# A change to a kernel

A Trainium2 kernel in raw Bass for eight cores. Each change is traced through the code before it is run; then its result is given, and at the end why.

## The inputs

From the reference program:

~~~python
D_MODEL = 1024
BATCH = 16
SEQ = 2048
DEPTH = 2
GRID_W = 64
CTX_LEN = 256
N_EVEN = (DEPTH + 1) // 2
N_ODD = DEPTH // 2
A_WIDTH = D_MODEL // 2
DIFF_HEADS = 4
DIFF_DH = 64
DIFF_VDIM = 2 * DIFF_DH
DIFF_QK = DIFF_HEADS * 2 * DIFF_DH
B_WIDTH = DIFF_HEADS * DIFF_VDIM
EVEN_IN = 3 * A_WIDTH + 2 * DIFF_QK + B_WIDTH
EVEN_MIX = A_WIDTH + B_WIDTH
C_WIDTH = D_MODEL // 2
C_GROUPS = 4
C_GROUP_DIM = C_WIDTH // C_GROUPS
NA_HEADS = 8
NA_DH = 64
D_WIDTH = NA_HEADS * NA_DH
ODD_IN = C_WIDTH + 3 * D_WIDTH
ODD_MIX = C_WIDTH + D_WIDTH
NA_KR_MAX = 8
NA_KC = 16
D_FF = 2816
N_EXPERTS = 8
TOP_K = 2
D_FF_EXPERT = 3584
ROPE_THETA = 10000.0
LN_EPS = 1e-5
RMS_EPS = 1e-5
Q_BLOCK = 128
NEG_INF = -1e30
DEEPNORM_ALPHA = (2 * DEPTH) ** 0.25
DEEPNORM_BETA = (8 * DEPTH) ** -0.25
kernel_name = 'hybrid_diffusion_conv_diffattn_fnet_natten_moe'
def setup_inputs(seed: int = 0) -> dict:
    key = jax.random.key(seed)
    ks = jax.random.split(key, 32)
    d = D_MODEL
    beta = DEEPNORM_BETA
    def nrm(k, shape, scale):
        return jax.random.normal(k, shape, jnp.float32) * scale
    return {
        'x': nrm(ks[0], (BATCH, SEQ, d), 1.0),
        'c': nrm(ks[1], (BATCH, d), 1.0),
        'ctx': nrm(ks[2], (BATCH, CTX_LEN, d), 1.0),
        'c_ctx': nrm(ks[3], (d,), 1.0),
        'w_mod': nrm(ks[4], (DEPTH, d, 6 * d), d ** -0.5),
        'b_mod': nrm(ks[5], (DEPTH, 6 * d), 0.02),
        'ln_g': 1.0 + nrm(ks[6], (DEPTH, 2, d), 0.02),
        'ln_b': nrm(ks[7], (DEPTH, 2, d), 0.02),
        'e_w_in': nrm(ks[8], (N_EVEN, d, EVEN_IN), d ** -0.5),
        'e_conv': nrm(ks[9], (N_EVEN, 3, A_WIDTH), 3 ** -0.5),
        'e_lam_q1': nrm(ks[10], (N_EVEN, DIFF_DH), 0.1),
        'e_lam_k1': nrm(ks[11], (N_EVEN, DIFF_DH), 0.1),
        'e_lam_q2': nrm(ks[12], (N_EVEN, DIFF_DH), 0.1),
        'e_lam_k2': nrm(ks[13], (N_EVEN, DIFF_DH), 0.1),
        'e_subln_g': 1.0 + nrm(ks[14], (N_EVEN, DIFF_VDIM), 0.02),
        'e_w_o': nrm(ks[15], (N_EVEN, EVEN_MIX, d), beta * EVEN_MIX ** -0.5),
        'e_ffn_gate': nrm(ks[16], (N_EVEN, d, D_FF), d ** -0.5),
        'e_ffn_up': nrm(ks[17], (N_EVEN, d, D_FF), d ** -0.5),
        'e_ffn_down': nrm(ks[18], (N_EVEN, D_FF, d), beta * D_FF ** -0.5),
        'o_w_in': nrm(ks[19], (N_ODD, d, ODD_IN), d ** -0.5),
        'o_rpb': nrm(ks[20], (N_ODD, NA_HEADS, 2 * NA_KR_MAX - 1, 2 * NA_KC - 1), 0.1),
        'o_w_o': nrm(ks[21], (N_ODD, ODD_MIX, d), beta * ODD_MIX ** -0.5),
        'o_router': nrm(ks[22], (N_ODD, d, N_EXPERTS), d ** -0.5),
        'o_exp_gate': nrm(ks[23], (N_ODD, N_EXPERTS, d, D_FF_EXPERT), d ** -0.5),
        'o_exp_up': nrm(ks[24], (N_ODD, N_EXPERTS, d, D_FF_EXPERT), d ** -0.5),
        'o_exp_down': nrm(ks[25], (N_ODD, N_EXPERTS, D_FF_EXPERT, d), beta * D_FF_EXPERT ** -0.5),
    }
~~~

## The kernel

This version passes the check below. Parts that the changes do not touch are left out, as marked.

~~~python
import contextlib
import itertools
import math
import numpy as np
import ml_dtypes
import concourse.bass as bass
import concourse.mybir as mybir
from concourse.ap import AP
from concourse.bass_utils import run_bass_kernel_spmd
F32 = mybir.dt.float32
BF16 = mybir.dt.bfloat16
I32 = mybir.dt.int32
# ... lines 13 to 26 left out
LAM_INIT0 = 0.8 - 0.6 * math.exp(-0.3 * 0)
D_FF = 2816
N_EXP = 8
D_FFE = 3584
GRID_W = 64
CHE = D_FFE // 128
NGRP = CHE // 4
TM = 512
MAXROW = 4096 + TM
class Sched:
    ENGS = ("pe", "act", "dve", "pool", "sp")
    def __init__(self, nc):
# ... lines 39 to 51 stand in the diff
    def end_capture(self):
        c = self.ops
        self.ops = self._stack.pop()
        return c
    def extend_interleaved(self, lists):
        n = max(len(l) for l in lists)
        for i in range(n):
            for l in lists:
                if i < len(l):
                    self.ops.append(l[i])
    def barrier(self, fn):
        self.ops.append(dict(eng="dve", fn=fn, reads=(), writes=(), dma=False, semkey=None,
                             barrier=True))
    def run(self):
        nc = self.nc
        ops = self.ops
        n = len(ops)
# ... lines 69 to 76 left out
        for i, o in enumerate(ops):
            if not o["dma"] and not o["barrier"]:
                last_any[o["eng"]] = i
            if o["barrier"]:
                keep = set(last_on_eng.values()) | set(dma_since_barrier)
                if last_barrier is not None:
# ... lines 83 to 101 left out
            for w in wr:
                if w in last_w:
                    d.add((last_w[w], "waw"))
                for q in readers.get(w, ()):
# ... lines 106 to 112 left out
            for (j, kind) in d:
                if j == i:
                    continue
                pj = ops[j]
# ... lines 117 to 119 left out
                if pj["eng"] == o["eng"]:
                    if o["eng"] == "pe":
# ... lines 122 to 125 left out
            if o.get("pace") in last_any:
                keep.add(last_any[o["pace"]])
            if o.get("free"):
# ... lines 129 to 132 left out
            if last_barrier is not None:
# ... lines 134 to 137 left out
            else:
                last_on_eng[o["eng"]] = i
        needed = [False] * n
        for i in range(n):
            for j in deps[i]:
                needed[j] = True
        sig = [None] * n
        cnt = {}
        for i, o in enumerate(ops):
            if o["dma"]:
                key = ("dma", o["semkey"])
                cnt[key] = cnt.get(key, 0) + 16
                sig[i] = (key, cnt[key], 16)
            elif needed[i]:
# ... lines 152 to 157 stand in the diff
        for i, o in enumerate(ops):
            e = o["eng"]
            w = {}
            for j in deps[i]:
                key, val, _ = sig[j]
                if val > w.get(key, 0):
                    w[key] = val
            for key, val in w.items():
                if key[0] == "dma" and issued.get(key, 0) > val and not (o["dma"] and ("dma", o["semkey"]) == key):
                    print("SCHED WARNING: partial DMA-sem wait", key, val, issued[key], "op", i, o["eng"])
            if o["dma"]:
                issued[("dma", o["semkey"])] = sig[i][1]
            wl = []
            for key, val in w.items():
                if waited[e].get(key, 0) >= val:
                    continue
                waited[e][key] = val
                wl.append((key, val))
            streams[e].append((i, wl))
        with contextlib.ExitStack() as st:
            sems = {}
            for s in sig:
                if s is not None and s[0] not in sems:
                    sems[s[0]] = st.enter_context(nc.semaphore("s%d" % len(sems)))
            self.n_sems = len(sems)
            block = st.enter_context(nc.Block())
            def make(engname):
                def emit(eng, items, mode):
                    for (i, wl) in items:
# ... lines 187 to 193 stand in the diff
                        inst = fn(eng) if fn is not None else eng.nop()
# ... lines 195 to 215 stand in the diff
            block.vector(make("dve"))
            block.gpsimd(make("pool"))
            block.sync(make("sp"))
def host_consts():
    c = {}
    c["ident"] = np.eye(128, dtype=np.float32).astype(ml_dtypes.bfloat16)
    c["ones"] = np.ones((128, 128), dtype=np.float32).astype(ml_dtypes.bfloat16)
    t = np.arange(L, dtype=np.int32)
    row = (t // GRID_W).astype(np.float32)
    col = (t % GRID_W).astype(np.float32)
    nf = 16
    inv = (np.float32(10000.0) ** (-np.arange(nf, dtype=np.float32) / np.float32(nf))).astype(np.float32)
# ... lines 228 to 247 left out
    vi = vf[:, 3:12, :].copy()
# ... lines 249 to 253 left out
CONST_DT = dict(ident=BF16, ones=BF16, ropec=BF16, ropes=BF16, dft_cl=BF16, dft_sl=BF16,
                dft_cc=BF16, dft_sc=BF16, namask=F32, trist=BF16)
W_SHAPES = dict(
# ... lines 257 to 264 left out
class K:
    def __init__(self, NB=2, stop=None, dumps=()):
# ... lines 267 to 272 left out
        self.S = Sched(nc)
# ... lines 274 to 278 left out
        for k, shp in W_SHAPES.items():
            T[k] = nc.dram_tensor(k, list(shp), F32, kind="ExternalInput")
        T["wgu"] = nc.dram_tensor("wgu", [N_EXP * NGRP, 128, 8192], F32, kind="ExternalInput")
        T["wdn"] = nc.dram_tensor("wdn", [N_EXP * 2, 128, CHE * 512], F32, kind="ExternalInput")
        T["wgub"] = nc.dram_tensor("wgub", [N_EXP * NGRP * 128 * 16384], U8, kind="Internal")
        T["wdnb"] = nc.dram_tensor("wdnb", [N_EXP * 2 * 128 * CHE * 1024], U8, kind="Internal")
        self.NTM = (NB * L * 2 - N_EXP) // TM + N_EXP
        T["hs"] = nc.dram_tensor("hs", [N_EXP * MAXROW * D * 2], U8, kind="Internal")
        T["ys"] = nc.dram_tensor("ys", [self.NTM * TM, D], F32, kind="Internal")
# ... lines 288 to 296 left out
        for k, v in hc.items():
# ... lines 298 to 322 left out
    def dump(self, name, ap, shape, dt, reads):
# ... lines 324 to 327 left out
        self.S.dma("sp", lambda e, t=t, ap=ap: e.dma_start(out=t.ap(), in_=ap), reads=reads,
                   writes=[("dbg", name)], semkey=("dbg", name))
        self.final_reads.append(("dbg", name))
    def phase_barrier(self):
        bt = self.bar_tile
        self.S.barrier(lambda e: e.memset(bt[:, 0:1], 0.0))
    def build(self):
        nc = self.nc
        S = self.S
        self.final_reads = []
        with contextlib.ExitStack() as st:
# ... lines 339 to 341 left out
            self.psum = st.enter_context(nc.psum_tensor("psum", [128, 8, 512], F32))
            self.ident = st.enter_context(nc.sbuf_tensor("ident_sb", [128, 128], BF16))
            self.ones = st.enter_context(nc.sbuf_tensor("ones_sb", [128, 128], BF16))
            self.bar_tile = st.enter_context(nc.sbuf_tensor("bar", [128, 4], F32))
            self.small = st.enter_context(nc.sbuf_tensor("small", [128, 64], F32))
            NG = self.NB * 4
# ... lines 348 to 367 left out
            self.iot = st.enter_context(nc.sbuf_tensor("iot", [128, 32], F32))
# ... lines 369 to 371 left out
            S.dma("sp", lambda e: e.dma_start(out=self.ident[:], in_=T["ident"].ap()), writes=["ident"], semkey="c_ident")
            S.dma("sp", lambda e: e.dma_start(out=self.ones[:], in_=T["ones"].ap()), writes=["ones"], semkey="c_ones")
            S.dma("sp", lambda e: e.dma_start(out=self.trist[:], in_=T["trist"].ap()), writes=["trist"], semkey="c_trist")
            self.phase_mod()
            self.moe_init()
            for b in range(self.NB):
                if self.stop == "mod":
                    break
                self.layer0(b)
                if self.stop and self.stop.startswith("l0"):
                    continue
                self.layer1(b)
            if not self.stop:
                self.moe()
# ... lines 386 to 391 stand in the diff
    def mod_list(self, i, ngs, offs, obm, omo, bank):
        S, T, R = self.S, self.T, self.R
        ps = self.psum
        nw = len(offs)
        wm = [self.view(o, (8, 512), F32) for o in offs]
        bms = [self.view(obm + j * 2048, (512,), F32) for j in range(2)]
        mos = [self.view(omo + j * 2048, (512,), F32) for j in range(2)]
        def load(n):
            ng, k = ngs[n], n % nw
            wsrc = T["w_mod"].ap()[i].rearrange("(k p) n -> p k n", p=128)[:, :, ng * 512:(ng + 1) * 512]
            S.dma("sp", lambda e: e.dma_start(out=wm[k], in_=wsrc), writes=[("wm", k)], semkey=("wm", k))
        def bload(n):
            ng, k = ngs[n], n % 2
            S.dma("sp", lambda e: e.dma_start(out=bms[k][0:R, :], in_=flat_ap(T["b_mod"], i * 6144 + ng * 512, [[0, R], [1, 512]])),
                  writes=[("bmod", k)], semkey=("bmod", k))
        def group(n):
            ng, w, bm, mo, k2 = ngs[n], wm[n % nw], bms[n % 2], mos[n % 2], n % 2
            def mm(e):
# ... lines 410 to 412 left out
            S.op("pe", mm, reads=["scT", ("wm", n % nw)], writes=[("ps", bank)])
            S.op("dve", lambda e: e.tensor_tensor(out=mo[0:R, :], in0=ps[0:R, bank, :], in1=bm[0:R, :], op=ALU.add),
                 reads=[("ps", bank), ("bmod", k2)], writes=[("mo", k2)])
            if ng // 2 in (1, 4):
                S.op("dve", lambda e: e.tensor_scalar(out=mo[0:R, :], in0=mo[0:R, :], scalar1=1.0, scalar2=None, op0=ALU.add),
                     reads=[("mo", k2)], writes=[("mo", k2)])
# ... lines 419 to 422 left out
            S.dma("sp", lambda e: e.dma_start(out=T["modv"].ap()[i][:, ng * 512:(ng + 1) * 512], in_=mo[0:R, :]),
                  reads=[("mo", k2)], writes=[("modv", i, ng)], semkey=("modv", k2))
# ... lines 425 to 436 left out
    def phase_mod(self):
        S, T, R, NB = self.S, self.T, self.R, self.NB
# ... lines 439 to 441 left out
        for r in range(R):
# ... lines 443 to 446 left out
            S.dma("sp", lambda e, src=src, r=r: e.dma_start(out=cT[:, :, r:r + 1], in_=src,
# ... lines 448 to 452 left out
        S.ops.extend(ml[0])
        sm = self.small
        lq = self.view(1024, (4, 64), F32)
        for n_, nm in enumerate(("e_lam_q1", "e_lam_k1", "e_lam_q2", "e_lam_k2")):
            S.dma("sp", lambda e, n_=n_, nm=nm: e.dma_start(out=lq[0:1, n_, :], in_=T[nm].ap()),
                  writes=[("lq", n_)], semkey=("lq", n_))
        junk = self.view(2048, (64,), F32)
        for h_ in range(2):
            S.op("dve", lambda e, h_=h_: e.tensor_tensor(out=junk[0:1, :], in0=lq[0:1, 2 * h_, :], in1=lq[0:1, 2 * h_ + 1, :], op=ALU.mult),
                 reads=[("lq", 2 * h_), ("lq", 2 * h_ + 1)], writes=["junk"])
            S.op("dve", lambda e, h_=h_: e.reduce_sum(out=sm[0:1, h_:h_ + 1], in_=junk[0:1, :], axis=AX.X),
                 reads=["junk"], writes=[("sm", h_)])
# ... lines 465 to 470 left out
        S.dma("sp", lambda e: e.dma_start(out=T["lamd"].ap()[0:1, 0:1], in_=sm[0:1, 5:6]),
              reads=[("sm", 5)], writes=["lamd"], semkey="lamd")
        S.dma("sp", lambda e: e.dma_start(out=sm[:, 8:9], in_=flat_ap(T["lamd"], 0, [[0, 128], [1, 1]])),
              reads=["lamd"], writes=["neglam"], semkey="neglam")
        S.dma("sp", lambda e: e.dma_start(out=sm[:, 10:11], in_=flat_ap(T["e_subln_g"], 0, [[1, 128], [1, 1]])),
# ... lines 476 to 478 left out
        for l in ml[1:]:
            S.ops.extend(l)
        self.dump("small", sm[:, :], (128, 64), F32, ["gsc", "neglam"])
    def bc_load(self, slot_ap, key, layer, row, j):
        T = self.T
        src = flat_ap(T["modv"], (layer * self.R + row) * 6144 + j * 1024, [[0, 128], [1, 1024]])
        self.S.dma("sp", lambda e: e.dma_start(out=slot_ap, in_=src), reads=[("modv", layer, 2 * j), ("modv", layer, 2 * j + 1)],
                   writes=[key], semkey=key)
    def bc_load_ln(self, slot_ap, key, name, layer, s):
        T = self.T
        src = flat_ap(T[name], (layer * 2 + s) * 1024, [[0, 128], [1, 1024]])
        self.S.dma("sp", lambda e: e.dma_start(out=slot_ap, in_=src), writes=[key], semkey=key)
    def modulate_transpose(self, xt, xkey, sc, sckey, sh, shkey, tmp, tmpkey, hb, hbkey, t, banks, h32=None, h32key=None):
        S = self.S
        ps = self.psum
        S.op("dve", lambda e: e.tensor_tensor(out=tmp, in0=xt, in1=sc, op=ALU.mult),
             reads=[xkey, sckey], writes=[tmpkey])
        if h32 is None:
            S.op("dve", lambda e: e.tensor_tensor(out=hb, in0=tmp, in1=sh, op=ALU.add),
                 reads=[tmpkey, shkey], writes=[hbkey])
        else:
            S.op("dve", lambda e: e.tensor_tensor(out=h32, in0=tmp, in1=sh, op=ALU.add),
                 reads=[tmpkey, shkey], writes=[h32key])
            S.op("act", lambda e: e.copy(out=hb, in_=h32), reads=[h32key], writes=[hbkey])
        for half in range(2):
            bank = banks[half]
            def tr(e, half=half, bank=bank):
                for kk in range(4):
                    k = half * 4 + kk
                    ins = e.matmul(ps[:, bank, kk * 128:(kk + 1) * 128], hb[:, k * 128:(k + 1) * 128],
                                   self.ident[:, :], start=True, stop=True)
                return ins
# ... lines 511 to 518 left out
        S = self.S
# ... lines 520 to 537 left out
        if val not in self._eps:
# ... lines 539 to 572 left out
def _tm_tile(self, b, layer, t, mode, wr_b=None, wo=None):
    S, T = self.S, self.T
    ps = self.psum
# ... lines 576 to 586 left out
    S.dma("sp", lambda e: e.dma_start(out=X, in_=src), reads=rk, writes=[kX], semkey=kX)
# ... lines 588 to 641 left out
    for half in range(2):
        bank = min(2 * r + half, 2) if (mode == "s3" and layer == 0) else 2 * r + half
        def tr(e, half=half, bank=bank):
            for kk in range(4):
                k = half * 4 + kk
                ins = e.matmul(ps[:, bank, kk * 128:(kk + 1) * 128], hb[:, k * 128:(k + 1) * 128], self.ident[:, :], start=True, stop=True)
            return ins
# ... lines 649 to 655 left out
def _tm_phase(self, b, layer, mode, wr_b=None, wo=None):
    S = self.S
# ... lines 658 to 686 left out
    S = self.S
# ... lines 688 to 701 left out
    S = self.S
# ... lines 703 to 715 left out
def _precast(self, n):
    S, T = self.S, self.T
    ngu = N_EXP * NGRP
    nd = N_EXP * 2
    for _ in range(n):
# ... lines 721 to 724 left out
        if i >= nd:
            i -= nd
            S.dma("pool", lambda e, i=i: e.dma_start(out=T["wgub"].ap().bitcast(BF16)[i * 1048576:(i + 1) * 1048576].rearrange("(a b) -> a b", b=2048),
                                                     in_=T["wgu"].ap()[i].rearrange("p (a b) -> (p a) b", b=2048)),
                  writes=[("wgub", i)], semkey="pc", free=True, pace="pe")
        else:
            j = i
            S.dma("pool", lambda e, j=j: e.dma_start(out=T["wdnb"].ap().bitcast(BF16)[j * (CHE * 65536):(j + 1) * (CHE * 65536)].rearrange("(a b) -> a b", b=1792),
                                                     in_=T["wdn"].ap()[j].rearrange("p (a b) -> (p a) b", b=1792)),
                  writes=[("wdnb", j)], semkey="pc", free=True, pace="pe")
K.precast = _precast
def _proj_fm(self, wst, wkeys, t0, size, bank):
    ps = self.psum
    def mm(e):
# ... lines 739 to 745 left out
    S = self.S
# ... lines 747 to 774 left out
def _l0_proj(self, b):
    S, T = self.S, self.T
    ps = self.psum
# ... lines 778 to 803 left out
    S.dma("sp", lambda e: e.dma_start(out=ropec, in_=T["ropec"].ap()), writes=["ropec"], semkey="ropec")
    S.dma("sp", lambda e: e.dma_start(out=ropes, in_=T["ropes"].ap()), writes=["ropes"], semkey="ropes")
    for c0 in (0, 257, 258, 2307):
        S.op("dve", lambda e, c0=c0: e.memset(ubuf[:, c0:c0 + 1], 0.0), writes=[("upad", c0)])
    def wload(dst, key, t0, n):
        S.dma("pool", lambda e: e.dma_start(out=dst.rearrange("p t k c -> p t (k c)"), in_=wt[t0:t0 + n].rearrange("t p f -> p t f")),
              writes=[key], semkey=key)
# ... lines 811 to 814 left out
        bank = t % 4
# ... lines 816 to 825 left out
    def proj(w, wkey, which, t0, size, bank):
        def mm(e):
# ... lines 828 to 835 left out
    def q_unit(hd, ti):
        t0, size = TOK_TILES[ti]
        w, wk = wqk[hd % 2], ("wqk", hd % 2)
# ... lines 839 to 848 left out
        for i, (bk, tab, tk) in enumerate(((bA, co, "ropec"), (bA, si, "ropes"), (bB, si, "ropes"), (bB, co, "ropec"))):
# ... lines 850 to 869 left out
    def c_conv(j, ti):
        t0, size = TOK_TILES[ti]
        w, wk = wcv[j % 2], ("wcv", j % 2)
# ... lines 873 to 886 left out
    def c_unit(j, ti):
        t0, size = TOK_TILES[ti]
        w, wk = wcv[j % 2], ("wcv", j % 2)
# ... lines 890 to 926 left out
def _l0_attn(self, b):
    S, T = self.S, self.T
    ps = self.psum
# ... lines 930 to 977 left out
    def front(n):
# ... lines 979 to 989 left out
        def mm(e):
# ... lines 991 to 1013 left out
    def rest(n):
        kind, g, kb = seq[n]
        for fn in events.pop(n, ()):
# ... lines 1017 to 1023 left out
        def mm(e):
# ... lines 1025 to 1069 left out
    en = [0]
# ... lines 1071 to 1092 left out
    S, T = self.S, self.T
    ps = self.psum
# ... lines 1095 to 1131 left out
def _router_tile(self, h32, hkey, wr_b, lt, junk, junkkey, r):
    S = self.S
    ps = self.psum
# ... lines 1135 to 1139 left out
    for half in range(2):
        bank = 4 + 2 * r + half
        def trl(e, half=half, bank=bank):
# ... lines 1143 to 1151 left out
    def mml(e):
        n_ = 0
# ... lines 1154 to 1163 left out
def _moe_init(self):
    S = self.S
    S.op("dve", lambda e: e.memset(self.rmask[:, :, :], 1.0), writes=["rmask"])
    S.op("dve", lambda e: e.memset(self.rmask[:, :, 0:1], 0.0), reads=["rmask"], writes=["rmask"])
    for e_ in range(N_EXP):
        S.op("dve", lambda e, e_=e_: e.memset(self.ebase[:, e_:e_ + 1], float(e_ * MAXROW)), writes=[("ebase", e_)])
    S.op("dve", lambda e: e.tensor_copy(out=self.rpos[:, :], in_=self.ebase[:, :]),
         reads=[("ebase", e_) for e_ in range(N_EXP)], writes=["rpos"])
    for i in range(32):
        S.op("dve", lambda e, i=i: e.memset(self.iot[:, i:i + 1], float(i)), writes=[("iot", i)])
    S.op("dve", lambda e: e.memset(self.zt[:, :], 0.0), writes=["zfill"])
def _pad_rows(self):
    S, T = self.S, self.T
    ps = self.psum
# ... lines 1178 to 1182 left out
    for j in range(4):
        S.op("dve", lambda e, j=j: e.tensor_scalar(out=pu[:, j, :], in0=pf, scalar1=float(j * 128), scalar2=None, op0=ALU.add), reads=["rpad"], writes=[("rpu", j)])
# ... lines 1185 to 1193 left out
def _route_group(self, b, g):
    S, T = self.S, self.T
    ps = self.psum
# ... lines 1197 to 1250 left out
def _moe_table(self):
    S = self.S
# ... lines 1253 to 1260 left out
    S.op("dve", lambda e: e.tensor_scalar(out=n, in0=n, scalar1=float(TM - 1), scalar2=None, op0=ALU.add), reads=["mt", "mcnt"], writes=["mt"])
    S.op("dve", lambda e: e.tensor_copy(out=ti[:, 0, 0:8], in_=n), reads=["mt"], writes=["mti"])
    S.op("dve", lambda e: e.tensor_scalar(out=ti[:, 0, 8:16], in0=ti[:, 0, 0:8], scalar1=int(math.log2(TM)), scalar2=None, op0=ALU.arith_shift_right),
# ... lines 1264 to 1268 left out
    S.op("dve", lambda e: e.tensor_tensor(out=f[:, :, :], in0=self.iot[:, :].unsqueeze(1).to_broadcast([128, 8, 32]),
                                          in1=_bcast_last(end, 32), op=ALU.is_ge), reads=["mt"], writes=["mtf"])
    ex, rw = g_[:, 1, :], g_[:, 2, :]
    S.op("dve", lambda e: e.tensor_reduce(out=ex, in_=f[:, :, :].rearrange("p e i -> p i e"), axis=AX.X, op=ALU.add), reads=["mtf"], writes=["mex"])
    S.op("dve", lambda e: e.tensor_scalar(out=ex, in0=ex, scalar1=float(N_EXP - 1), scalar2=None, op0=ALU.min), reads=["mex"], writes=["mex"])
    h_ = self.view(0, (8, 32), F32)
    S.op("dve", lambda e: e.tensor_tensor(out=h_[:, :, :], in0=f[:, :, :], in1=_bcast_last(dcn, 32), op=ALU.mult), reads=["mtf", "mdc"], writes=["mth"])
    S.op("dve", lambda e: e.tensor_tensor(out=f[:, 0:7, :], in0=f[:, 0:7, :], in1=_bcast_last(n[:, 0:7], 32), op=ALU.mult), reads=["mtf", "mt"], writes=["mtf"])
    S.op("dve", lambda e: e.tensor_reduce(out=rw, in_=f[:, 0:7, :].rearrange("p e i -> p i e"), axis=AX.X, op=ALU.add), reads=["mtf"], writes=["mrw"])
    S.op("dve", lambda e: e.tensor_tensor(out=rw, in0=self.iot[:, :], in1=rw, op=ALU.subtract), reads=["mrw"], writes=["mrw"])
    md = g_[:, 3, :]
    S.op("dve", lambda e: e.tensor_reduce(out=md, in_=h_[:, :, :].rearrange("p e i -> p i e"), axis=AX.X, op=ALU.add), reads=["mth"], writes=["mtv"])
    S.op("dve", lambda e: e.tensor_scalar(out=md, in0=md, scalar1=cnt[:, 0:1], scalar2=None, op0=ALU.add), reads=["mtv", "mcnt"], writes=["mtv"])
    S.op("dve", lambda e: e.scalar_tensor_tensor(out=md, in0=rw, scalar=-float(TM), in1=md, op0=ALU.mult, op1=ALU.add), reads=["mrw", "mtv"], writes=["mtv"])
# ... lines 1283 to 1288 stand in the diff
    v = g_[:, 3, :]
    def emit(slot, src, srck, mul, add):
        S.op("dve", lambda e: e.tensor_scalar(out=v, in0=src, scalar1=float(mul), scalar2=float(add), op0=ALU.mult, op1=ALU.add),
             reads=[srck], writes=["mtv"])
        S.op("dve", lambda e: e.tensor_copy(out=ti[:, slot, :], in_=v), reads=["mtv"], writes=[("mtt", slot)])
    for gr in range(NGRP):
        emit(1 + gr, ex, "mex", NGRP * 128 * 16384, gr * 128 * 16384)
    for n_ in range(2):
        emit(8 + n_, ex, "mex", 2 * 128 * CHE * 1024, n_ * 128 * CHE * 1024)
    nz, zz = h_[:, 2, :], h_[:, 3, :]
    S.op("dve", lambda e: e.tensor_scalar(out=nz, in0=h_[:, 0, :], scalar1=1.0, scalar2=None, op0=ALU.min), reads=["mth"], writes=["mnz"])
    S.op("dve", lambda e: e.tensor_scalar(out=zz, in0=nz, scalar1=-1.0, scalar2=1.0, op0=ALU.mult, op1=ALU.add), reads=["mnz"], writes=["mzz"])
# ... lines 1301 to 1303 left out
    emit(10, rw, "mrw", D * 2, 0)
    dl = g_[:, 1, 8:16]
    S.op("dve", lambda e: e.tensor_tensor(out=dl, in0=end, in1=n, op=ALU.subtract), reads=["mt", "mex"] + [("mtt", 8 + n_) for n_ in range(2)], writes=["mdl"])
    S.op("dve", lambda e: e.scalar_tensor_tensor(out=dl, in0=dl, scalar=float(TM), in1=self.ebase[:, :], op0=ALU.mult, op1=ALU.subtract),
# ... lines 1308 to 1316 left out
    for e_ in range(N_EXP):
        S.op("dve", lambda e, e_=e_: e.tensor_scalar(out=sf[:, 2 * NS:3 * NS], in0=sf[:, 0:NS], scalar1=float(e_ * MAXROW), scalar2=dd[:, e_:e_ + 1],
                                                     op0=ALU.is_ge, op1=ALU.mult), reads=["msf", "mdd"], writes=["mst"])
# ... lines 1320 to 1323 left out
def _moe(self):
    S, T = self.S, self.T
    ps = self.psum
# ... lines 1327 to 1330 left out
    NTM = self.NTM
    o = 0
    hid = self.view(o, (CHE, 512), BF16)
    o += CHE * 1024
    hT = [self.view(o + i * 8192, (8, 512), BF16) for i in range(2)]
# ... lines 1336 to 1338 left out
    wd = [self.view(o + i * CHE * 1024, (CHE, 512), BF16) for i in range(2)]
    o += 2 * CHE * 1024
# ... lines 1341 to 1347 left out
    hg = [hflat[:, 8192 + i * 4096:8192 + (i + 1) * 4096].rearrange("p (s d) -> p s d", s=4) for i in range(2)]
    uid = [0]
    def dyn(e, slot, i, tens, nbytes, fn):
        uid[0] += 1
        with e.register("dyn%d" % uid[0]) as r:
            e.reg_load(r, self.mti[0:1, slot, i:i + 1])
            v = e.snap(r, donate=True, min_val=0, max_val=tens.shape[0] - nbytes)
            return fn(tens.ap()[bass.ds(v, nbytes)])
    pck = [("wgub", i) for i in range(N_EXP * NGRP)] + [("wdnb", j) for j in range(N_EXP * 2)]
    hsk = [("hs", G, k, t) for G in range(self.NB * 4) for k in range(2) for t in range(4)]
    def loads_g(i, gr):
        w = wg[(i * NGRP + gr) % 3]
        S.dma("sp", lambda e: dyn(e, 1 + gr, i, T["wgub"], 128 * 16384, lambda a: e.dma_start(
            out=w.rearrange("p a b c -> p (a b c)").bitcast(U8), in_=a.rearrange("(p f) -> p f", p=128))),
              tile=i, reads=[("mtt", 1 + gr), ("mtt", 15)] + pck, writes=[("mwg", (i * NGRP + gr) % 3)], semkey=("mwg", (i * NGRP + gr) % 3))
    def loads_d(i, n_):
        S.dma("sp", lambda e: dyn(e, 8 + n_, i, T["wdnb"], 128 * CHE * 1024, lambda a: e.dma_start(
            out=wd[n_].rearrange("p a b -> p (a b)").bitcast(U8), in_=a.rearrange("(p f) -> p f", p=128))),
              tile=i, reads=[("mtt", 8 + n_), ("mtt", 15)] + pck, writes=[("mwd", n_)], semkey=("mwd", n_))
    def load_h(i):
# ... lines 1368 to 1388 stand in the diff
        for c4 in range(4):
            c = gr * 4 + c4
            pr = c % 2
            for which, bank in ((0, pr), (1, 2 + pr)):
                def mk(N, which=which, bank=bank, c4=c4):
                    def mm(e):
                        for k in range(8):
# ... lines 1396 to 1425 stand in the diff
    for s_ in range(4):
        S.op("dve", lambda e, s_=s_: e.memset(yo[s_], 0.0), writes=[("myo", s_, 0), ("myo", s_, 1)])
    for eg in ("pe", "act", "dve", "sp"):
        S.op(eg, lambda e: e.nop(), reads=md)
    load_h(0)
    for gr in range(3):
# ... lines 1432 to 1438 stand in the diff
                load_h(i + 1)
            gateup(i, gr)
# ... lines 1441 to 1448 stand in the diff
                loads_d(i + 1, n_)
    self.ysk = [("ys", i, s_) for i in range(NTM) for s_ in range(4)]
K.moe = _moe
def _combine(self):
    S, T = self.S, self.T
    self.phase_barrier()
    NBUF = 6
    o = 0
    bcs = []
    for i in range(2 + self.NB):
        bcs.append(self.view(o, (1024,), F32))
# ... lines 1460 to 1470 left out
    def loads(n):
# ... lines 1472 to 1475 left out
        S.dma("sp", lambda e: e.dma_start(out=X, in_=T["xres"].ap()[b, 256 + lt * 128:256 + (lt + 1) * 128, :]), writes=[("cX", r)], semkey=("cX", r))
# ... lines 1477 to 1480 left out
    def comp(n):
# ... lines 1482 to 1506 left out
        S.dma("sp", lambda e: e.dma_start(out=T["out"].ap()[b, lt * 128:(lt + 1) * 128, :], in_=Z), reads=[("cZ", r)], writes=[("out", b, lt)],
              semkey=("cout", r))
        self.final_reads.append(("out", b, lt))
    N = len(tiles)
# ... lines 1511 to 1524 left out
def _ffn_l0(self, b):
    S, T = self.S, self.T
    ps = self.psum
# ... lines 1528 to 1534 left out
    wg = [take(8192, (2, 8, 256), BF16) for _ in range(4)]
    wd = [take(11264, (11, 512), BF16) for _ in range(4)]
    hid = take(NCF * 1024, (NCF, 512), BF16)
    bcs = [take(4096, (1024,), F32) for _ in range(8)]
    X = [take(4096, (1024,), F32) for _ in range(2)]
    Y = [take(4096, (1024,), F32) for _ in range(2)]
    W = [take(4096, (1024,), F32) for _ in range(2)]
    hb = [take(2048, (1024,), BF16) for _ in range(2)]
    sg = [take(1024, (512,), BF16) for _ in range(2)]
    assert o <= self.ARENA_BYTES, o
    NG = NCF // 2
    fk = [("wfgub", i) for i in range(NG)] + [("wfdb", q) for q in range(4)]
    def loads_g(n):
        T_, gr = n // NG, n % NG
# ... lines 1549 to 1551 left out
        S.dma("sp", lambda e: e.dma_start(out=w.rearrange("p a b c -> p (a b c)"), in_=T["wfgub"].ap()[gr]),
              reads=fk, writes=[("fwg", n % 4)], semkey=("fwg", n % 4))
    def loads_d(T_, q):
        if T_ >= len(TOK_TILES):
            return
        S.dma("sp", lambda e: e.dma_start(out=wd[q].rearrange("p a b -> p (a b)"), in_=T["wfdb"].ap()[q]),
# ... lines 1558 to 1584 left out
    def xload(t):
        src = T["xres"].ap()[b, t * 128:(t + 1) * 128, :]
        S.dma("sp", lambda e: e.dma_start(out=X[t % 2], in_=src), writes=[("fX", t % 2)], semkey=("fX", t % 2))
    def tail(t, bo):
# ... lines 1589 to 1620 left out
        def segE():
            for half in range(2):
                bank = 6 + half
                def tr(e, half=half, bank=bank):
                    for kk in range(4):
                        k = half * 4 + kk
                        ins = e.matmul(ps[:, bank, kk * 128:(kk + 1) * 128], h[:, k * 128:(k + 1) * 128], self.ident[:, :], start=True, stop=True)
                    return ins
# ... lines 1629 to 1640 left out
    for ti, (t0, size) in enumerate(TOK_TILES):
        bo = 2 if ti == 0 else 5
        for c in range(NCF):
            w, wk = wg[gn % 4], ("fwg", gn % 4)
            pr = c % 2
            cc = (c % 2) * 128
            for which, bank in ((0, pr), (1, 2 + pr)):
                def mm(e, which=which, bank=bank, w=w, cc=cc, t0=t0, size=size):
# ... lines 1649 to 1659 left out
        for s_ in range(size // 128):
# ... lines 1661 to 1682 left out
def _precast_ffn(self, n):
    S, T = self.S, self.T
    for _ in range(n):
# ... lines 1686 to 1689 left out
        if i < NCF // 2:
            S.dma("pool", lambda e, i=i: e.dma_start(out=T["wfgub"].ap()[i].rearrange("p (a b) -> (p a) b", b=2048),
                                                     in_=T["wfgu"].ap()[i].rearrange("p (a b) -> (p a) b", b=2048)),
                  writes=[("wfgub", i)], semkey="pf", free=True, pace="pe")
        else:
            q = i - NCF // 2
            S.dma("pool", lambda e, q=q: e.dma_start(out=T["wfdb"].ap()[q].rearrange("p (a b) -> (p a) b", b=1408),
                                                     in_=T["wfd"].ap()[q].rearrange("p (a b) -> (p a) b", b=1408)),
                  writes=[("wfdb", q)], semkey="pf", free=True, pace="pe")
# ... lines 1699 to 1713 left out
def _s2_l1(self, b):
    S, T = self.S, self.T
    ps = self.psum
# ... lines 1717 to 1731 left out
    S.dma("sp", lambda e: e.dma_start(out=ccs[:, 0, :], in_=T["dft_cc"].ap()), writes=[("ccs", 0)], semkey=("ccs", 0))
    S.dma("sp", lambda e: e.dma_start(out=ccs[:, 1, :], in_=T["dft_sc"].ap()), writes=[("ccs", 1)], semkey=("ccs", 1))
# ... lines 1734 to 1806 left out
def _na_l1(self, b):
    S, T = self.S, self.T
    ps = self.psum
# ... lines 1810 to 1830 left out
    S.dma("sp", lambda e: e.dma_start(out=msk, in_=T["namask"].ap()), writes=["msk"], semkey="namask")
# ... lines 1832 to 1840 left out
        bank = t % 8
# ... lines 1842 to 1850 left out
    for j in range(4):
        for nm, dst, base, tiles in (("q", qf, 4, LAT_TILES), ("k", kf, 8, TOK_TILES)):
            w = wq[wn[0] % 4]
            wk = ("wq", wn[0] % 4)
            wn[0] += 1
            S.dma("pool", lambda e, w=w, base=base, j=j: e.dma_start(out=w.rearrange("p k c -> p (k c)"), in_=w1[base + j]), writes=[wk], semkey=wk)
# ... lines 1857 to 1862 left out
    def tables(j):
        tb = j % 2
        S.dma("sp", lambda e: e.dma_start(out=raw, in_=T["rpbt"].ap()[2 * j:2 * j + 2].rearrange("h p f -> p h f")), writes=["raw"], semkey="raw")
# ... lines 1866 to 1884 left out
    def front(n):
        u = units[n]
        sb = 2 * (n % 2)
        N = u["nr"] * 64
# ... lines 1889 to 1893 left out
        def mm(e):
# ... lines 1895 to 1898 left out
    def mid(n):
        u = units[n]
        sb = 2 * (n % 2)
        N = u["nr"] * 64
# ... lines 1903 to 1925 left out
    def out(n):
        u = units[n]
        es = n % 4
        N = u["nr"] * 64
# ... lines 1930 to 1933 left out
        def mm(e):
# ... lines 1935 to 1998 left out
        for half in range(2):
# ... lines 2000 to 2032 left out
~~~

## The check

Each version is built for the chip and then run in the instruction-level simulator with its race detector on. The run must end, and the outputs must be finite and agree with the reference within bounds. A version can fail by a data race, a semaphore race, a deadlock, NaN or inf, wrong values, a read of memory that it has not written, or a refusal by the build. The simulator fills memory that was never written with NaN and refuses most reads of bytes that still belong to an earlier tile.

## Change 1, to the kernel above

~~~diff
--- before.py
+++ after.py
@@ -39,13 +39,13 @@
         self.nc = nc
         self.ops = []
         self._stack = []
-    def op(self, eng, fn, reads=(), writes=(), tile=None, half=None, none=None):
+    def op(self, eng, fn, reads=(), writes=(), tile=None, alts=None):
         self.ops.append(dict(eng=eng, fn=fn, reads=tuple(reads), writes=tuple(writes),
-                             dma=False, semkey=None, barrier=False, tile=tile, half=half, none=none))
+                             dma=False, semkey=None, barrier=False, tile=tile, alts=alts))
     def dma(self, queue, fn, reads=(), writes=(), semkey=None, free=False, tile=None, pace=None):
         assert semkey is not None
         self.ops.append(dict(eng=queue, fn=fn, reads=tuple(reads), writes=tuple(writes),
-                             dma=True, semkey=semkey, barrier=False, free=free, tile=tile, half=fn, none=None, pace=pace))
+                             dma=True, semkey=semkey, barrier=False, free=free, tile=tile, alts=(fn, fn), pace=pace))
     def capture(self):
         self._stack.append(self.ops)
         self.ops = []
@@ -152,6 +152,14 @@
                 key = ("eng", o["eng"])
                 cnt[key] = cnt.get(key, 0) + 1
                 sig[i] = (key, cnt[key], 1)
+        before = {}
+        top = {}
+        for i, o in enumerate(ops):
+            t = o.get("tile")
+            if t is not None and not o["dma"] and t not in before:
+                before[t] = dict(top)
+            if sig[i] is not None and not o["dma"]:
+                top[sig[i][0]] = sig[i][1]
         streams = {e: [] for e in self.ENGS}
         waited = {e: {} for e in self.ENGS}
         issued = {}
@@ -187,7 +195,7 @@
                         for key, val in wl:
                             eng.wait_ge(sems[key], val)
                         o = ops[i]
-                        fn = o["fn"] if mode == 2 else (o["half"] if mode == 1 else o["none"])
+                        fn = o["fn"] if mode == 3 else (o["alts"][mode - 1] if mode else None)
                         s = sig[i]
                         if fn is None and s is None:
                             continue
@@ -195,21 +203,40 @@
                         if s is not None:
                             assert inst is not None, "op %d returned no instruction" % i
                             inst.then_inc(sems[s[0]], s[2])
+                def bulk(eng, items, tile):
+                    for key, val in before[tile].items():
+                        eng.wait_ge(sems[key], val)
+                    ns = sum(1 for i, _ in items if sig[i] is not None)
+                    if ns:
+                        self.tick(engname, eng).then_inc(sems[("eng", engname)], ns)
+                    post = {}
+                    for _, wl in items:
+                        for key, val in wl:
+                            post[key] = max(val, post.get(key, 0))
+                    for key, val in post.items():
+                        if val > before[tile].get(key, 0) and key != ("eng", engname):
+                            eng.wait_ge(sems[key], val)
                 def body(eng):
                     for n_, (tile, grp) in enumerate(itertools.groupby(streams[engname], key=lambda x: ops[x[0]].get("tile"))):
                         items = list(grp)
                         if tile is None:
-                            emit(eng, items, 2)
+                            emit(eng, items, 3)
                             continue
                         with eng.register("md_%s_%d" % (engname, n_)) as r:
                             eng.reg_load(r, self.mode_ap(tile))
-                            with eng.If_eq(r, 2):
-                                emit(eng, items, 2)
+                            with eng.If_eq(r, 3):
+                                emit(eng, items, 3)
                             with eng.Else():
-                                with eng.If_eq(r, 1):
-                                    emit(eng, items, 1)
+                                with eng.If_eq(r, 2):
+                                    emit(eng, items, 2)
                                 with eng.Else():
-                                    emit(eng, items, 0)
+                                    with eng.If_eq(r, 1):
+                                        emit(eng, items, 1)
+                                    with eng.Else():
+                                        if engname == "sp":
+                                            emit(eng, items, 0)
+                                        else:
+                                            bulk(eng, items, tile)
                 return body
             block.tensor(make("pe"))
             block.scalar(make("act"))
@@ -386,6 +413,14 @@
                 self.combine()
             self.phase_barrier()
             S.op("sp", lambda e: e.nop(), reads=self.final_reads)
+            bt = self.bar_tile
+            def tick(en, e):
+                if en == "pe":
+                    return e.matmul(self.psum[:, 7, 0:1], self.ident[:, :], self.ident[:, 0:1], start=True, stop=True)
+                if en == "act":
+                    return e.copy(out=bt[:, 1:2], in_=self.iot[:, 1:2])
+                return e.memset(bt[:, 2:3], 0.0)
+            S.tick = tick
             S.mode_ap = lambda i: self.mti[0:1, 15, i:i + 1]
             S.run()
         return nc
@@ -1283,6 +1318,8 @@
     S.op("dve", lambda e: e.tensor_scalar(out=h_[:, 0, :], in0=md, scalar1=0.5, scalar2=None, op0=ALU.is_ge), reads=["mtv", "mth"], writes=["mth"])
     S.op("dve", lambda e: e.tensor_scalar(out=h_[:, 1, :], in0=md, scalar1=float(TM // 2) + 0.5, scalar2=None, op0=ALU.is_ge), reads=["mtv", "mth"], writes=["mth"])
     S.op("dve", lambda e: e.tensor_tensor(out=h_[:, 0, :], in0=h_[:, 0, :], in1=h_[:, 1, :], op=ALU.add), reads=["mth"], writes=["mth"])
+    S.op("dve", lambda e: e.tensor_scalar(out=h_[:, 1, :], in0=md, scalar1=float(TM * 3 // 4) + 0.5, scalar2=None, op0=ALU.is_ge), reads=["mtv", "mth"], writes=["mth"])
+    S.op("dve", lambda e: e.tensor_tensor(out=h_[:, 0, :], in0=h_[:, 0, :], in1=h_[:, 1, :], op=ALU.add), reads=["mth"], writes=["mth"])
     S.op("dve", lambda e: e.tensor_copy(out=ti[:, 15, :], in_=h_[:, 0, :]), reads=["mth"], writes=[("mtt", 15)])
     S.op("dve", lambda e: e.tensor_scalar(out=rw, in0=rw, scalar1=float((MAXROW - TM) // TM), scalar2=float(TM), op0=ALU.min, op1=ALU.mult), reads=["mrw"], writes=["mrw"])
     S.op("dve", lambda e: e.scalar_tensor_tensor(out=rw, in0=ex, scalar=float(MAXROW), in1=rw, op0=ALU.mult, op1=ALU.add), reads=["mrw", "mex"], writes=["mrw"])
@@ -1368,21 +1405,20 @@
         S.dma("pool", lambda e: dyn(e, 10, i, T["hs"], TM * D * 2, lambda a: e.dma_start(
             out=hg[i % 2][:, :, :].bitcast(U8), in_=a.rearrange("(s p d) -> p s d", p=128, d=2 * D))),
               reads=[("mtt", 10)] + hsk + self.padk, writes=[("mhg", i % 2)], semkey=("mhg", i % 2))
-    def trans(i):
-        for k2 in range(8):
-            bank = 6 + k2 % 2
-            def tr(e, k2=k2, bank=bank):
-                for s_ in range(4):
-                    ins = e.matmul(ps[:, bank, s_ * 128:(s_ + 1) * 128], hg[i % 2][:, s_, k2 * 128:(k2 + 1) * 128], self.ident[:, :], start=True, stop=True)
-                return ins
-            S.op("pe", tr, reads=[("mhg", i % 2), "ident"], writes=[("ps", bank)])
-            if k2 % 2 == 0:
-                S.op("act", lambda e, k2=k2, bank=bank: e.copy(out=hT[i % 2][:, k2, :], in_=ps[:, bank, :]), reads=[("ps", bank)], writes=[("mhT", i % 2, k2)])
-            else:
-                S.op("dve", lambda e, k2=k2, bank=bank: e.tensor_copy(out=hT[i % 2][:, k2, :], in_=ps[:, bank, :]), reads=[("ps", bank)], writes=[("mhT", i % 2, k2)])
+    def trans(i, k2, tile=None):
+        bank = 6 + k2 % 2
+        def tr(e):
+            for s_ in range(4):
+                ins = e.matmul(ps[:, bank, s_ * 128:(s_ + 1) * 128], hg[i % 2][:, s_, k2 * 128:(k2 + 1) * 128], self.ident[:, :], start=True, stop=True)
+            return ins
+        S.op("pe", tr, reads=[("mhg", i % 2), "ident"], writes=[("ps", bank)], tile=tile, alts=(tr, tr))
+        if k2 % 2 == 0:
+            f = lambda e: e.copy(out=hT[i % 2][:, k2, :], in_=ps[:, bank, :])
+            S.op("act", f, reads=[("ps", bank)], writes=[("mhT", i % 2, k2)], tile=tile, alts=(f, f))
+        else:
+            f = lambda e: e.tensor_copy(out=hT[i % 2][:, k2, :], in_=ps[:, bank, :])
+            S.op("dve", f, reads=[("ps", bank)], writes=[("mhT", i % 2, k2)], tile=tile, alts=(f, f))
     md = [("mtt", 15)]
-    def tick(bank):
-        return lambda e: e.matmul(ps[:, bank, 0:1], self.ident[:, :], self.ident[:, 0:1], start=True, stop=True)
     def gateup(i, gr):
         w = wg[(i * NGRP + gr) % 3]
         wk = ("mwg", (i * NGRP + gr) % 3)
@@ -1396,30 +1432,35 @@
                             ins = e.matmul(ps[:, bank, 0:N], w[:, which, k, c4 * 128:(c4 + 1) * 128], hT[i % 2][:, k, 0:N], start=(k == 0), stop=(k == 7))
                         return ins
                     return mm
-                S.op("pe", mk(512), reads=[wk] + md + [("mhT", i % 2, k) for k in range(8)], writes=[("ps", bank)], tile=i, half=mk(256), none=tick(bank))
+                S.op("pe", mk(512), reads=[wk] + md + [("mhT", i % 2, k) for k in range(8)], writes=[("ps", bank)], tile=i, alts=(mk(256), mk(384)))
             def ms(N, pr=pr):
                 return lambda e: e.activation(out=sg[pr][:, 0:N], in_=ps[:, pr, 0:N], func=AF.Silu)
             def mh(N, pr=pr, c=c):
                 return lambda e: e.tensor_tensor(out=hid[:, c, 0:N], in0=ps[:, 2 + pr, 0:N], in1=sg[pr][:, 0:N], op=ALU.mult)
-            S.op("act", ms(512), reads=[("ps", pr)] + md, writes=[("msg", pr)], tile=i, half=ms(256), none=ms(1))
-            S.op("dve", mh(512), reads=[("ps", 2 + pr), ("msg", pr)] + md, writes=[("mhid", c)], tile=i, half=mh(256), none=mh(1))
+            S.op("act", ms(512), reads=[("ps", pr)] + md, writes=[("msg", pr)], tile=i, alts=(ms(256), ms(384)))
+            if gr >= 5 and i + 1 < NTM:
+                trans(i + 1, (gr - 5) * 4 + c4, i)
+            S.op("dve", mh(512), reads=[("ps", 2 + pr), ("msg", pr)] + md, writes=[("mhid", c)], tile=i, alts=(mh(256), mh(384)))
     def down(i, n_):
         for s_ in range(4):
             bank = 4 + s_ % 2
+            def tk(e, bank=bank):
+                return e.matmul(ps[:, bank, 0:1], self.ident[:, :], self.ident[:, 0:1], start=True, stop=True)
             def mm(e, s_=s_, bank=bank):
                 for c in range(CHE):
                     ins = e.matmul(ps[:, bank, :], hid[:, c, s_ * 128:(s_ + 1) * 128], wd[n_][:, c, :], start=(c == 0), stop=(c == CHE - 1))
                 return ins
-            S.op("pe", mm, reads=[("mwd", n_)] + md + [("mhid", c) for c in range(CHE)], writes=[("ps", bank)], tile=i, half=mm if s_ < 2 else tick(bank), none=tick(bank))
+            S.op("pe", mm, reads=[("mwd", n_)] + md + [("mhid", c) for c in range(CHE)], writes=[("ps", bank)], tile=i,
+                 alts=(mm if s_ < 2 else tk, mm if s_ < 3 else tk))
             y = yo[s_][:, n_ * 512:(n_ + 1) * 512]
             if s_ % 2 == 0:
                 f = lambda e, y=y, bank=bank: e.copy(out=y, in_=ps[:, bank, :])
                 f1 = lambda e, y=y, bank=bank: e.copy(out=y[:, 0:1], in_=ps[:, bank, 0:1])
-                S.op("act", f, reads=[("ps", bank)] + md, writes=[("myo", s_, n_)], tile=i, half=f if s_ < 2 else f1, none=f1)
+                S.op("act", f, reads=[("ps", bank)] + md, writes=[("myo", s_, n_)], tile=i, alts=(f if s_ < 2 else f1, f))
             else:
                 f = lambda e, y=y, bank=bank: e.tensor_copy(out=y, in_=ps[:, bank, :])
                 f1 = lambda e, y=y, bank=bank: e.tensor_copy(out=y[:, 0:1], in_=ps[:, bank, 0:1])
-                S.op("dve", f, reads=[("ps", bank)] + md, writes=[("myo", s_, n_)], tile=i, half=f if s_ < 2 else f1, none=f1)
+                S.op("dve", f, reads=[("ps", bank)] + md, writes=[("myo", s_, n_)], tile=i, alts=(f if s_ < 2 else f1, f if s_ < 3 else f1))
             if n_ == 1:
                 S.dma("pool", lambda e, s_=s_: e.dma_start(out=T["ys"].ap()[i * TM + s_ * 128:i * TM + (s_ + 1) * 128, :], in_=yo[s_]),
                       reads=[("myo", s_, 0), ("myo", s_, 1)], writes=[("ys", i, s_)], semkey=("myo", s_))
@@ -1432,7 +1473,8 @@
         loads_g(0, gr)
     loads_d(0, 0)
     loads_d(0, 1)
-    trans(0)
+    for k2 in range(8):
+        trans(0, k2)
     for i in range(NTM):
         for gr in range(NGRP):
             if gr == 2 and i + 1 < NTM:
@@ -1441,8 +1483,6 @@
             nx = i * NGRP + gr + 3
             if nx < NTM * NGRP:
                 loads_g(nx // NGRP, nx % NGRP)
-        if i + 1 < NTM:
-            trans(i + 1)
         for n_ in range(2):
             down(i, n_)
             if i + 1 < NTM:
~~~

### Trace

1. Hunks in order.
 - `op`/`dma`: `half`/`none` become `alts`.
 - `run`: adds `before[t]`, the engine-semaphore counts ahead of tile t's first compute op.
 - `emit`: mode 3 runs `fn`, modes 1 and 2 run `alts[mode-1]`, mode 0 runs None.
 - `bulk`: new empty-tile path for every engine but sp.
 - `tick`: PE writes bank 7 column 0, ACT writes `bt[:,1:2]`, others memset `bt[:,2:3]`.
 - `_moe_table`: third threshold at 384.5, so slot 15 holds 0 to 3.
 - `trans`: split per k2 and tagged tile i, banks 6 and 7.
 - `gateup`/`down`: a 384-row variant. The prologue loops k2.

2. Modes. `md` is compared with 0.5, 256.5 and 384.5, and `h_[:, 1, :]` is added twice. 200 rows give 1, 300 give 2, 400 give 3. Mode 1 uses `mk(256)` and row blocks s_=0,1. Mode 2 uses `mk(384)`, runs `mm` for s_<3, then `tk` and `f1` at s_=3. The full ACT copy at s_=2 follows a real `mm`. Every `hid` column read was written in the same mode. `nz` clamps the sum to 1, so a value of 3 leaves it unchanged.

3. Moved transposes. Are eight issued, and does skipping them lose data? `gr >= 5` gives groups 5 and 6, hence k2 = 0..7. `load_h(i+1)` was called at gr 2. The target `hT[(i+1)%2]` was last read by gateup(i-1). Banks 6 and 7 are disjoint from 0..3 and 4..5. With tile i empty, trans(i+1) is skipped, which matters only if i+1 is live. The table lays experts' tiles consecutively, `end` being cumulative, so empty tiles should form the tail; part of that table is left out. `f` is a local of each `trans` call, so late binding does no harm.

4. Stream grouping. PE, ACT and DVE ops of tile i are contiguous, giving one group per tile. On sp, gr 4..6 already issue tile i+1's loads, followed by `loads_d(i+1, n_)`, also tile i+1; the order stays monotone. `before` skips DMAs and starts at the gateup(i,0) matmul. Every engine therefore waits for all compute ops of tile i-1.

5. Does `bulk` deadlock? Take the first empty tile j. PE, ACT and DVE wait only on counts from before j, each of which finishes without tile j. All then tick, adding their whole `ns`, before any post wait. sp emits its own waits on PE values that the tick satisfies, and its nops add 16. PE's post wait on the group-6 load needs sp, which needs PE's already issued tick. No cycle exists.

6. Tick operands. The PE tick writes `ps[:, 7, 0:1]`; its last DVE reader belongs to an earlier tile and lies under `before`. ACT reads `iot`, written in `moe_init`. ACT and DVE use different columns of `bt`. A later tick on an engine waits for its own earlier count. All operands are legal and initialised.

7. The tick comes ahead of the post waits, so a consumer may see an engine as done before that engine has waited for its DMAs. Which DMA buffers relied on that wait? First `hg`: `load_h(j+2)` waits on PE's count for trans(j), and PE may have ticked without waiting for `load_h(j)`. Both write the same buffer under key `("mhg", i % 2)`. The scheduler also has `if w in last_w: d.add((last_w[w], "waw"))`, a direct dependency on the earlier DMA. The filter at 117 to 119 is left out; on the printed line the writes are ordered.

8. Next the weight semaphores. In empty tiles sp's increments are nops on one sequencer, in order. Even if sp runs ahead of PE's post wait, reaching value V requires the V increment. The live loads of tile j-1 had been waited for by PE when it consumed them. No mixture arises.

9. Next the output store: `reads=[("myo", s_, 0), ("myo", s_, 1)], writes=[("ys", i, s_)], semkey=("myo", s_)`. It carries no tile tag, so it runs in empty tiles too. Its semaphore gains 16 per tile: store(j-1) takes it to 16j, store(j) to 16(j+1). What holds store(j) until store(j-1) has landed? The `ys` keys differ, so there is no waw edge, and both stores only read `yo`. An indirect link did: ACT (s_ 0,2) or DVE (s_ 1,3) waits for store(j-1) before its copy of tile j, and store(j) waits on that copy's count. The earlier mode-0 path kept it, since `emit` placed each op's wait before `f1`.

10. Now the same chain in `bulk`. DVE waits on `before[j]`, which holds only engine semaphores, then `then_inc(sems[("eng", engname)], ns)`, and only afterwards waits for `("dma", ("myo", 3))` at 16j. Pool's store(j) for s_=3 waits for a DVE count inside tile j, which the tick already supplies. It can be issued while store(j-1) is in flight. Both DMAs add to one semaphore, and DVE's wait for 16j is pending.

11. Does pool's queue order them? Pool issues store(j-1) s_=3, then `load_h(j+1)`, then four stores of tile j. Issue order is not completion order: the Trainium skill's DMA page says up to 16 engines finish independently and that, with two DMAs in flight on one semaphore, increments of the later can fill the earlier's count. With 14 increments from store(j-1) and 2 from store(j), 16j is reached while store(j-1) still has data outstanding. Different increments can thus meet that wait. The `SCHED WARNING` test does not see this, because it compares `issued` in program order, where store(j) follows the wait.

12. Is an empty tile reached? If NB is 2 and L is 2048, `NTM` is (8192-8)//512+8 = 23. Routing 8192 rows to eight experts fills 23 tiles only when nearly every expert leaves an almost empty last tile; about 20 is usual. The path very likely runs, and its first trip already has a real store(j-1). Data stays right there: empty tiles write nothing to `yo`, and store(j) reads stale finite values.

13. Weighing. Mode arithmetic, banks, initialisation and progress hold. The one unclosed place is the `("myo", s_)` semaphore, whose wait lost its ordering against the next store when the tick moved ahead of it. It depends on a detector that does not treat pool's stores as completing in order, so a pass remains possible. The forecast is a semaphore race on the first empty tile.

Verdict before the run: it fails with a semaphore race (chance of passing: 40 in 100).

### Result

The version failed with a semaphore race.

~~~text
SemaphoreRace: Activation (I-84684) waits for semaphore $209 s109 >= 304, which can be met by Pool (I-104897) (incremented it to 304) and also by Pool (I-104909) (incremented it to 320): on hardware the wait may pass after either.
~~~

## Trying a fix

Steps 9 to 11 found it. `s109` is ACT's `("myo", 0)` or `("myo", 2)`: 304 = 16 × 19, the wait in tile 19 for store(18), Pool's I-104897; I-104909 is store(19), which reaches 320. `bulk` must wait before the tick; `("mhg", ...)` gets the same cure, its direct edge being left out.

~~~diff
--- before.py
+++ after.py
@@ -207,13 +207,16 @@
                     for key, val in before[tile].items():
                         eng.wait_ge(sems[key], val)
-                    ns = sum(1 for i, _ in items if sig[i] is not None)
-                    if ns:
-                        self.tick(engname, eng).then_inc(sems[("eng", engname)], ns)
                     post = {}
                     for _, wl in items:
                         for key, val in wl:
                             post[key] = max(val, post.get(key, 0))
+                    early = [key for key in post if key[0] == "dma" and key[1][0] in ("myo", "mhg")]
+                    for key in early:
+                        eng.wait_ge(sems[key], post[key])
+                    ns = sum(1 for i, _ in items if sig[i] is not None)
+                    if ns:
+                        self.tick(engname, eng).then_inc(sems[("eng", engname)], ns)
                     for key, val in post.items():
-                        if val > before[tile].get(key, 0) and key != ("eng", engname):
+                        if key not in early and val > before[tile].get(key, 0) and key != ("eng", engname):
                             eng.wait_ge(sems[key], val)
                 def body(eng):
~~~

Store(j) needs the ACT or DVE tick, now after that engine's wait for store(j-1). No cycle arises: store(j-1) and `load_h(j+1)` need only work ahead of tile j. Weight waits stay behind the tick, since their loads need its counts. The remaining risk is a second race there, on `("mwg", ...)` or `("mwd", n_)`, though sp's nops run in order. Chance of passing: 80 in 100.

The patched version passed the check.

The run confirms that the patched version passes; it was not run on a chip. The patch cures the fault: store(j) needs a tick that follows the wait for store(j-1). The need for the `"mhg"` part is unproven.

Three claims in the try need correction:
- "its direct edge being left out": the waw line is printed; left out is some of the code that handles such edges, at 117 to 119 and 122 to 125. If the edge is kept, the next load's increments come after those that the wait counted, and `("mhg", ...)` needs no cure.
- "must wait before the tick": an edge between the stores would also do.
- "since their loads need its counts": not for `("mwd", n_)`, whose loads follow `down(i, n_)` of the tile before.

## Why change 1 failed

The message fits the rule for DMA increments: a wait for at least a count races with an increment beyond it that is ordered neither after the wait nor after the increments that the wait counted. The Trainium skill's DMA page agrees: two DMAs in flight on one semaphore can fill each other's count.

Before the change, each wait stood ahead of the instruction whose increment released the next store.

On a chip the wait could really pass early. Damage is unlikely: empty tiles never write `yo`, and they should form the tail, though part of the table code is left out.

The trace in hindsight. Steps 9 to 11 decided it, and the result bears them out.

Step 4 overreaches with "Every engine therefore waits for all compute ops of tile i-1". Only `bulk` reads `before`, so this holds for PE, ACT and DVE in empty tiles; sp emits its own waits, modes 1 to 3 do not use it, and `top` counts signalled ops only.

Steps 3 and 7 rest partly on left-out lines, and step 12's "about 20 is usual" is an estimate. The result settles the doubt whether the empty path is reached and whether the detector objects. The trace named no second fault, and the patched version showed none.

To carry over. When per-op waits are merged into one early signal plus later waits, check each DMA wait that stood before a signal: if that signal releases the next DMA on the same semaphore, the wait must stay ahead of it, unless something else orders the two DMAs.
